# A change to a kernel

A Trainium2 kernel in raw Bass. Each change is traced through the code before it is run; then its result is given, and at the end why.

## The inputs

From the reference program:

~~~python
D_MODEL = 1024
BATCH = 1
SEQ = 4096
DEPTH = 1
DEC_BATCH = 8
DEC_SEQ = 1
PAST_LEN = 1024
PAGE_SIZE = 128
HEAD_DIM = 64
N_FOX_HEADS = 6
W_FOX = N_FOX_HEADS * HEAD_DIM
SSM_GROUP = 16
N_SSM_GROUPS = 24
W_SSM = N_SSM_GROUPS * SSM_GROUP
SSM_STATE = 64
N_MEM_HEADS = 4
W_MEM = N_MEM_HEADS * HEAD_DIM
N_MEM = 256
W_MIX = W_FOX + W_SSM + W_MEM
IN_SIZES = (W_FOX, W_FOX, W_FOX, N_FOX_HEADS, W_FOX, W_SSM, W_SSM, W_MEM, W_MEM)
D_IN = sum(IN_SIZES)
Q_BLOCK = 128
RMS_EPS = 1e-6
POOL_NUM = 5
POOL_DEN = 4
DT_MIN = 1e-3
DT_MAX = 1e-1
FORGET_BIAS_INIT = 2.0
kernel_name = 'hymba_fox_s5_memory_decoder_step'
~~~

The reference program's inputs, by name, type and shape:

~~~text
x_prompt: float32 [1, 4096, 1024]
x_sample: float32 [8, 1, 1024]
mem_prompt: float32 [1, 256, 1024]
cache_k: float32 [1, 80, 128, 6, 64]
cache_v: float32 [1, 80, 128, 6, 64]
cache_logf: float32 [1, 80, 128, 6]
state_ssm: float32 [1, 8, 24, 64, 2]
cache_mem_k: float32 [1, 8, 256, 4, 64]
cache_mem_v: float32 [1, 8, 256, 4, 64]
page_table: int32 [8, 8]
g_norm: float32 [1, 1024]
w_in: float32 [1, 1024, 2822]
b_f: float32 [1, 6]
lam_re: float32 [1, 24, 64]
lam_im: float32 [1, 24, 64]
log_dt: float32 [1, 24]
b_re: float32 [1, 24, 64, 16]
b_im: float32 [1, 24, 64, 16]
c_re: float32 [1, 24, 16, 64]
c_im: float32 [1, 24, 16, 64]
d_skip: float32 [1, 24, 16]
w_glu: float32 [1, 384, 384]
b_glu: float32 [1, 384]
g_mem: float32 [1, 1024]
w_mem_kv: float32 [1, 1024, 512]
w_out: float32 [1, 1024, 1024]
g_final: float32 [1024]
~~~

## The kernel

This version passes the check below. Parts that the changes do not touch are left out, as marked.

~~~python
from contextlib import ExitStack
import concourse.bass as bass
from concourse import mybir
F32 = mybir.dt.float32
F32R = mybir.dt.float32r
BF16 = mybir.dt.bfloat16
I32 = mybir.dt.int32
I64 = mybir.dt.int64
ALU = mybir.AluOpType
ACT = mybir.ActivationFunctionType
AX = mybir.AxisListType
P = 128
D = 1024
T = 4096
HD = 64
# ... lines 16 to 18 left out
KD = D // P
# ... lines 20 to 28 left out
def at(per, i, n):
    return per * (i + 1) + n
# ... lines 31 to 56 left out
def project_prompt(nc, c, x_prompt, w_in, g_norm, k_out, v_out):
    TB = 1024
# ... lines 59 to 73 left out
    NG = KD * 2
# ... lines 75 to 80 left out
    with ExitStack() as s:
        def sb(name, shape, dt=F32):
            return s.enter_context(nc.sbuf_tensor(name, shape, dt))
        def sem(name):
            return s.enter_context(nc.semaphore(name))
# ... lines 86 to 108 left out
        def _(sp):
            with nc.allow_non_contiguous_dma(reason="1024 gains"):
                sp.dma_start(gn[:], g_norm.rearrange("o (k p) -> p (o k)", p=P)).then_inc(g_loaded, 16)
            with sp.Fori(0, NTB) as i:
                sp.wait_ge(lo_done, at(NG, i, 0))
# ... lines 114 to 123 left out
        def _(dve):
            dve.sem_inc(lo_done, NG)
            dve.sem_inc(wlo_done, NSEG)
# ... lines 127 to 137 left out
            with dve.Fori(0, NTB) as i:
# ... lines 139 to 151 left out
                for g in range(NG):
                    k, h = g // 2, g % 2
                    dve.wait_ge(hi_done, NG * i + g + 1)
# ... lines 155 to 160 left out
        def _(pe):
            pe.sem_inc(proj_done, NO)
            with pe.Fori(0, NTB) as i:
                pe.wait_ge(xn_done, NT * (i + 1))
                for g in range(NG):
                    k, h = g // 2, g % 2
                    pe.wait_ge(lo_done, at(NG, i, g - 1))
# ... lines 168 to 171 left out
                pe.wait_ge(lo_done, at(NG, i, NG))
                for n, (si, m, h) in enumerate(outs):
# ... lines 174 to 179 left out
                    for k in range(KD):
                        for xs, ws in ((xhi, whi), (xlo, whi), (xhi, wlo)):
# ... lines 182 to 184 left out
                            elif SEGS[si][0] == "u":
# ... lines 186 to 188 left out
                            last = pe.matmul(dst, lhsT, rhs, start=(k == 0 and ws is whi and xs is xhi),
                                             stop=(k == KD - 1 and ws is wlo))
                    last.then_inc(proj_done, 1)
        @block.scalar
        def _(act):
            act.sem_inc(evac_done, NO)
            for j in range(2):
                act.sem_inc(f_stored[j], fper[j])
            for j in range(4):
                act.sem_inc(t_stored[j], 16 * 4)
            act.sem_inc(u_stored, 16)
            act.wait_ge(g_loaded, 16)
            with act.Fori(0, NTB) as i:
                for g in range(NG):
                    k, h = g // 2, g % 2
                    act.wait_ge(tr_done, NG * i + g + 1)
# ... lines 205 to 207 left out
                for n, (si, m, h) in enumerate(outs):
# ... lines 209 to 225 left out
                    elif name == "u":
# ... lines 227 to 249 left out
def forget_gates(nc, c, b_f, logf_out):
    NT = T // P
    with ExitStack() as s:
        def sb(name, shape, dt=F32):
            return s.enter_context(nc.sbuf_tensor(name, shape, dt))
        def sem(name):
            return s.enter_context(nc.semaphore(name))
# ... lines 257 to 277 left out
        def _(dve):
# ... lines 279 to 285 left out
            done(dve.tensor_scalar(zn[:], z[:], -1.0, None, ALU.mult))
            done(dve.tensor_tensor(za[:], z[:], zn[:], ALU.min))
            done(dve.tensor_scalar(zn[:], z[:], 0.0, None, ALU.min))
            dve.wait_ge(act_step, 2)
            done(dve.tensor_tensor(lf[:], zn[:], sp_[:], ALU.subtract))
            for h in range(NF):
                dve.tensor_tensor_scan(pre[:, h, :], c.ones[:, 0:NT], lf[:, :, h], 0.0, ALU.mult,
                                       ALU.add).then_inc(dve_step, 1)
            dve.memset(prex[:, 0, :], 0.0).then_inc(dve_step, 1)
            dve.wait_ge(dve_step, 12)
            dve.tensor_copy(prex[:, 1:NT, :], pre[:, :, 0:NT - 1].rearrange("p h t -> p t h")).then_inc(dve_step, 1)
            dve.wait_ge(pe_step, 1)
            dve.tensor_scalar(c.negc[:], cum.rearrange("p (t h) -> p h t", h=NF), -1.0, None, ALU.mult
                              ).then_inc(dve_step, 1)
            dve.wait_ge(pe_step, 2)
            dve.tensor_copy(rows[:, 0, :], c.bank[1][:, 0:P]).then_inc(dve_step, 1)
            dve.wait_ge(pe_step, 3)
            dve.tensor_copy(rows[0:NF * NT - P, 1, :], c.bank[2][0:NF * NT - P, 0:P]).then_inc(dve_step, 1)
            dve.wait_ge(dve_step, 16)
            dve.sem_inc(dve_step, 1)
        @block.scalar
        def _(act):
            act.wait_ge(dve_step, 3)
            act.activation(ez[:], za[:], ACT.Exp).then_inc(act_step, 1)
            act.wait_ge(act_step, 1)
            act.activation(sp_[:], ez[:], ACT.Ln, bias=1.0).then_inc(act_step, 1)
        @block.tensor
        def _(pe):
            pe.wait_ge(dve_step, 13)
            pe.matmul(cum, c.upper[:], lf[:].rearrange("p t h -> p (t h)"), start=True, stop=False)
            pe.matmul(cum, c.ones[:], prex[:].rearrange("p t h -> p (t h)"), start=False, stop=True
                      ).then_inc(pe_step, 1)
            pe.wait_ge(dve_step, 14)
            negc = c.negc[:].rearrange("p h t -> p (h t)")
            pe.transpose(c.bank[1][:, 0:P], negc[:, 0:P], c.ident[:]).then_inc(pe_step, 1)
            pe.transpose(c.bank[2][0:NF * NT - P, 0:P], negc[:, P:NF * NT], c.ident[:]).then_inc(pe_step, 1)
def fox_prompt(nc, c, k_out, v_out):
    NB = T // 512
    NT = T // P
    KG = 4
    k_h = k_out.rearrange("l o (t p) h d -> (l o h) p t d", p=P)
    v_h = v_out.rearrange("l o (g t p) h d -> (l o h) g p t d", p=P, t=KG)
    q_h = c.q_t.rearrange("(h d) t -> h d t", d=HD)
    g_h = c.gate_t.rearrange("(h d) t -> h d t", d=HD)
    m_h = c.mix_t.rearrange("(h d) t -> h d t", d=HD)
    c_h = c.negc_rows.rearrange("h (o t) -> h o t", o=1)
    SB, XB, NPRE, TB, OB = 2, 2, 3, 5, 6
    pre = [(b, r, ch, 512 if ch < b else (r + 1) * P) for b in range(NB) for r in range(4) for ch in range(b + 1)]
    pre_end = [4 * (b + 1) * (b + 2) // 2 for b in range(NB)]
    main = [(b, j, max(0, (j - 4 * b) * P)) for b in range(NB) for j in range(4 * b + 4)]
    main_end = [sum(4 * x + 4 for x in range(b + 1)) for b in range(NB)]
    NPR, NMN = len(pre), len(main)
    NG = NT // KG
    LASTB = NB - 1
    QS = 4
    with ExitStack() as s:
        def sb(name, shape, dt=F32):
            return s.enter_context(nc.sbuf_tensor(name, shape, dt))
        def sem(name):
            return nc.alloc_semaphore(name)
        q2 = sb("q2", [P, 2, 512])
        qhi = sb("qhi", [P, QS, 512], F32R)
        qlo = sb("qlo", [HD + 2, QS, 512], F32R)
        qone = sb("qone", [HD + 2, QS, 512], F32R)
        ktok = sb("ktok", [P, NT, HD])
        khl = sb("khl", [P, NT, 2, HD])
        kst = sb("kst", [P, T], F32R)
        kone = sb("kone", [HD + 2, T], F32R)
        vone = sb("vone", [P, NT, P])
        gate = sb("gate_a", [HD, T])
        ncol = sb("ncol", [P, NT])
        p = sb("p", [P, 3, 512])
        pm = sb("pm", [P, 4, NB])
        nm = sb("nm", [P, 2, 4])
        mrow = sb("mrow", [4, 2, P], F32R)
        rec = sb("rec", [HD, 512])
        on = sb("on", [HD, 512])
        og = sb("og", [HD, 2, 512])
        q_in = [sem("q_in0"), sem("q_in1")]
        g_in = [sem(f"g_in{b}") for b in range(NB)]
# ... lines 366 to 372 stand in the diff
        block = s.enter_context(nc.Block())
        def heads(engine, body):
            with engine.Fori(0, NF - 1) as h:
                body(h, False)
            body(NF - 1, True)
        @block.sync
        def _(sp):
            def load_q(h, b):
                sp.dma_start(q2[0:HD, b % 2, :], q_h[h, :, 512 * b:512 * (b + 1)]).then_inc(q_in[b % 2], 16)
                sp.dma_start(q2[HD:P, b % 2, :], q_h[h, :, 512 * b:512 * (b + 1)]).then_inc(q_in[b % 2], 16)
                sp.dma_start(gate[:, 512 * b:512 * (b + 1)], g_h[h, :, 512 * b:512 * (b + 1)]).then_inc(g_in[b], 16)
            def load_vc(h, g):
                sp.dma_start(vone[:, KG * g:KG * (g + 1), 0:HD], v_h[h, g]).then_inc(vc_in[g], 16)
                sp.dma_start(kone[HD + 1:HD + 2, 512 * g:512 * (g + 1)].bitcast(F32), c_h[h, :, 512 * g:512 * (g + 1)]
# ... lines 387 to 393 stand in the diff
            def body(h, last):
                for b in range(NB):
# ... lines 396 to 414 stand in the diff
            load_q(0, 1)
            sp.wait_ge(ones_set, 5)
# ... lines 417 to 422 stand in the diff
        @block.gpsimd
        def _(pool):
            pool.memset(vone[:, :, HD:P], 1.0).then_inc(ones_set, 1)
            pool.wait_ge(ones_set, 1)
            pool.memset(kone[HD:HD + 2, :].bitcast(F32), 1.0).then_inc(ones_set, 1)
            pool.wait_ge(ones_set, 2)
            pool.memset(qlo[HD:HD + 2, :, :].bitcast(F32), 0.0).then_inc(ones_set, 1)
            pool.wait_ge(ones_set, 3)
            pool.memset(qone[HD:HD + 2, :, :].bitcast(F32), 1.0).then_inc(ones_set, 1)
            pool.wait_ge(ones_set, 4)
# ... lines 433 to 439 stand in the diff
            def split_k(h):
                dve.wait_ge(k_in, 16 * (h + 1))
                dve.tensor_copy(khl[:, :, 0, :].bitcast(F32R), ktok[:]).then_inc(khl_done, 1)
                dve.wait_ge(khl_done, 2 * h + 1)
                dve.tensor_tensor(khl[:, :, 1, :].bitcast(F32R), ktok[:], khl[:, :, 0, :], ALU.subtract).then_inc(khl_done, 1)
            def split_q(h, b):
                n, d = 3 * (NB * h + b), b % QS
                dve.wait_ge(q_in[b % 2], 32 * (NB // 2 * h + b // 2 + 1))
                dve.tensor_copy(qhi[:, d, :], q2[:, b % 2, :]).then_inc(q_ready, 1)
                dve.wait_ge(q_ready, n + 1)
                dve.tensor_copy(qone[0:HD, d, :], qhi[0:HD, d, :].bitcast(F32)).then_inc(q_ready, 1)
                dve.tensor_tensor(qlo[0:HD, d, :], q2[0:HD, b % 2, :], qhi[0:HD, d, :].bitcast(F32), ALU.subtract).then_inc(q_ready, 1)
            def k_one(h, g):
                dve.wait_ge(kst_done, NG * h + g + 1)
                dve.tensor_copy(ncol[:, KG * g:KG * (g + 1)], c.negc[:, h, KG * g:KG * (g + 1)]).then_inc(kone_done, 1)
                dve.tensor_copy(kone[0:HD, 512 * g:512 * (g + 1)], kst[0:HD, 512 * g:512 * (g + 1)].bitcast(F32)
                                ).then_inc(kone_done, 1)
            def maxima(h, n0, n1):
                for n in range(n0, n1):
                    b, r, ch, w = pre[n]
                    dve.wait_ge(pre_s, NPR * h + n + 1)
# ... lines 461 to 467 stand in the diff
                        dve.tensor_copy(mrow[:, b % 2, :], c.bank[TB][0:4, 0:P]).then_inc(mrow_done, 1)
            def finish(h, b):
                dve.wait_ge(pv, at(NMN, h, main_end[b]))
                ob = c.bank[OB + b % 2]
                dve.reciprocal(rec[:], ob[HD:P, :]).then_inc(o_rec, 1)
                dve.wait_ge(o_rec, NB * h + b + 1)
                dve.tensor_tensor(on[:], ob[0:HD, :], rec[:], ALU.mult).then_inc(o_norm, 1)
                dve.wait_ge(o_norm, at(NB, h, b + 1))
                dve.wait_ge(g_in[b], 16 * (h + 1))
                dve.wait_ge(o_stored[b % 2], at(16 * NB // 2, h, 16 * (b // 2)))
                dve.tensor_tensor(og[:, b % 2, :], on[:], gate[:, 512 * b:512 * (b + 1)], ALU.mult
# ... lines 479 to 510 stand in the diff
            act.sem_inc(ex, NMN)
            def k_turned(h, g):
                act.wait_ge(ktr, NG * h + g + 1)
                act.activation(kst[:, 512 * g:512 * (g + 1)], c.bank[TB][:], ACT.Copy).then_inc(kst_done, 1)
            def body(h, last):
                for n, (b, j, q0) in enumerate(main):
                    if j == 0:
                        act.wait_ge(kone_done, 2 * (NG * h + b + 1))
                    act.wait_ge(sc, NMN * h + n + 1)
                    act.wait_ge(pv, at(NMN, h, n - 2))
                    act.activation(p[:, n % 3, q0:512], c.bank[n % SB][:, q0:512], ACT.Exp,
                                   bias=ncol[:, j:j + 1]).then_inc(ex, 1)
                    if b == LASTB and not last and j and j % KG == 0:
                        k_turned(h + 1, j // KG - 1)
                if not last:
                    k_turned(h + 1, NG - 1)
            for g in range(NG):
                k_turned(0, g)
            heads(act, body)
        @block.tensor
        def _(pe):
            pe.sem_inc(pv, NMN)
            def turn_k(h, g):
                pe.wait_ge(khl_done, 2 * (h + 1))
                if not (isinstance(h, int) and h == 0 and g == 0):
                    pe.wait_ge(kst_done, NG * h + g)
                for t in range(KG):
                    tr = pe.transpose(c.bank[TB][:, t * P:(t + 1) * P],
                                      khl[:, KG * g + t, :, :].rearrange("p a d -> p (a d)"), c.ident[:])
                tr.then_inc(ktr, 1)
            def maxima_to_rows(h, b, turned):
                pe.wait_ge(nm_done, NB * h + b + 1)
                pe.wait_ge(kst_done, turned)
                pe.transpose(c.bank[TB][0:4, 0:P], nm[:, b % 2, :], c.ident[:]).then_inc(nm_tr, 1)
            def first_pass(h, n0, n1):
                for n in range(n0, n1):
                    b, r, ch, w = pre[n]
                    if r == 0 and ch == 0:
# ... lines 549 to 555 stand in the diff
                                   start=True, stop=True)
                    if ch == b:
                        mm = pe.matmul(bank[:, w - P:w], c.identb[:], c.mask_qk[:], start=False, stop=True,
                                       skip_group_check=True)
                    mm.then_inc(pre_s, 1)
            def weighted(h, n):
                b, j, q0 = main[n]
                pe.wait_ge(ex, at(NMN, h, n + 1))
                if j == 0:
                    pe.wait_ge(o_norm, at(NB, h, b - 1))
                pe.matmul(c.bank[OB + b % 2][:, q0:512], vone[:, j, :], p[:, n % 3, q0:512], start=(j == 0),
                          stop=(j == 4 * b + 3), skip_group_check=True).then_inc(pv, 1)
# ... lines 568 to 576 stand in the diff
                    mm = pe.matmul(bank[:, q0:512], kone[:, j * P:(j + 1) * P], qlo[:, b % QS, q0:512], start=False, stop=True)
                    if j >= 4 * b:
# ... lines 579 to 601 stand in the diff
                if not last:
                    turn_k(h + 1, NG - 1)
            turn_k(0, 0)
            pe.wait_ge(ones_set, 5)
# ... lines 606 to 612 stand in the diff
    NB = T // 512
    MT = NMEM // P
    with ExitStack() as s:
        def sb(name, shape, dt=F32):
            return s.enter_context(nc.sbuf_tensor(name, shape, dt))
        def sem(name):
            return s.enter_context(nc.semaphore(name))
        x = sb("mem_x", [P, MT, D])
        w = sb("mem_w", [P, KD, 2 * WM])
        gm = sb("mem_g", [P, KD])
        xt = sb("mem_xt", [P, KD, NMEM])
        junk = sb("mem_junk", [P, D], BF16)
        ss, rin, rstd = sb("mem_ss", [P, MT]), sb("mem_rin", [P, MT]), sb("mem_rstd", [P, MT])
        kv = sb("mem_kv", [P, MT, 2 * WM])
        kt = sb("mem_kt", [P, 2, NMEM])
        q = sb("mem_q", [P, 2, 2, 512])
        gate = sb("mem_gate", [HD, 2, NM, 512])
        nmax, tot, rtot = sb("mem_nmax", [P, 2, NM]), sb("mem_tot", [P, 2, NM]), sb("mem_rtot", [P, 2, NM])
        p = sb("mem_p", [P, 2, NM, NMEM])
        pn = sb("mem_pn", [P, 2, NM, NMEM])
        pt = sb("mem_pt", [P, 2, NM, MT, 512])
        og = sb("mem_og", [HD, 2, NM, 512])
        loaded, step, powed, pe1 = sem("mem_loaded"), sem("mem_step"), sem("mem_powed"), sem("mem_pe")
        q_in = [sem("mem_q_in0"), sem("mem_q_in1")]
        s_done, max_done, exp_done, norm_done, tr_done, pt_done = (
            sem(n) for n in ("mem_s", "mem_max", "mem_exp", "mem_norm", "mem_tr", "mem_ptd"))
        r_done, o_done, og_done = sem("mem_r"), sem("mem_o"), sem("mem_ogd")
        o_stored = [sem("mem_st0"), sem("mem_st1")]
        kv_stored = sem("mem_kv_stored")
        block = s.enter_context(nc.Block())
        NT = 4
        q_v = c.qm_t.rearrange("(a p) (b t) -> b p a t", p=P, t=512)
        g_v = c.gate_t[WF + WS:D].rearrange("(h d) (b t) -> b d h t", d=HD, t=512)
        m_v = c.mix_t[WF + WS:D].rearrange("(h d) (b t) -> b d h t", d=HD, t=512)
        @block.sync
        def _(sp):
            with nc.allow_non_contiguous_dma(reason="1024 gains"):
                sp.dma_start(gm[:], g_mem.rearrange("o (k p) -> p (o k)", p=P)).then_inc(loaded, 16)
            sp.dma_start(x[:], mem.rearrange("o (t p) d -> p (o t) d", p=P)).then_inc(loaded, 16)
            sp.dma_start(w[:], w_kv.rearrange("o (k p) n -> p (o k) n", p=P)).then_inc(loaded, 16)
            with sp.Fori(0, NB // 2) as i:
                for j in range(2):
                    sp.wait_ge(og_done, at(2 * NM, i, (j - 1) * NM + NM))
                    sp.dma_start(q[:, j], q_v[2 * i + j]).then_inc(q_in[j], 16)
                    sp.dma_start(gate[:, j], g_v[2 * i + j]).then_inc(q_in[j], 16)
        @block.gpsimd
        def _(pool):
            pool.wait_ge(step, MT + 1)
            pool.tensor_tensor(rstd[:], rin[:], c.minus_half[:, 0:MT], ALU.pow).then_inc(powed, 1)
        @block.vector
        def _(dve):
            for sem_ in (og_done,):
                dve.sem_inc(sem_, 2 * NM)
            dve.sem_inc(pt_done, 4 * NT)
            dve.sem_inc(norm_done, 2 * NT * NM)
            dve.wait_ge(loaded, 48)
            for t in range(MT):
                dve.tensor_tensor_reduce(junk[:], x[:, t, :], x[:, t, :], 1.0, 0.0, ALU.mult, ALU.add,
                                         ss[:, t:t + 1]).then_inc(step, 1)
                dve.wait_ge(step, t + 1)
            dve.tensor_scalar(rin[:], ss[:], 1.0 / D, EPS, ALU.mult, ALU.add).then_inc(step, 1)
            dve.wait_ge(powed, 1)
            for t in range(MT):
                dve.tensor_scalar(x[:, t, :], x[:, t, :], rstd[:, t:t + 1], None, ALU.mult).then_inc(step, 1)
            for k in range(KD):
                dve.wait_ge(pe1, k + 1)
                dve.tensor_scalar(xt[:, k, :], c.bank[k % 4][:, 0:NMEM], gm[:, k:k + 1], None, ALU.mult
                                  ).then_inc(step, 1)
            for t in range(MT):
                dve.wait_ge(pe1, KD + t + 1)
                dve.tensor_copy(kv[:, t, :], c.bank[4 + t][:]).then_inc(step, 1)
            dve.wait_ge(pe1, KD + MT + 1)
            dve.tensor_copy(kt[:].rearrange("p a n -> p (a n)"), c.bank[0][:]).then_inc(step, 1)
            def prepare(i, j, t):
                n = 4 * j + t
                for a in range(2):
                    dve.wait_ge(s_done, 16 * i + 2 * n + a + 1)
                    dve.tensor_reduce(nmax[:, t % 2, a:NM:2],
                                      c.bank[2 * (t % 2) + a][:].rearrange("p (h k) -> p h k", h=2), AX.X, ALU.max,
                                      negate=True).then_inc(max_done, 1)
            def finish(i, j, t):
                n = 4 * j + t
                dve.wait_ge(exp_done, at(2 * NT * NM, i, NM * (n + 1)))
                dve.reciprocal(rtot[:, t % 2, :], tot[:, t % 2, :]).then_inc(r_done, 1)
                dve.wait_ge(r_done, 8 * i + n + 1)
                dve.wait_ge(tr_done, at(32, i, 4 * (n - 1)))
                for h in range(NM):
                    dve.tensor_scalar(pn[:, t % 2, h, :], p[:, t % 2, h, :], rtot[:, t % 2, h:h + 1], None,
                                      ALU.mult).then_inc(norm_done, 1)
                for b in range(2):
                    dve.wait_ge(tr_done, at(32, i, 4 * n + 2 * b + 2))
                    dve.tensor_copy(pt[:, j, 2 * b:2 * b + 2, :, t * P:(t + 1) * P],
                                    c.bank[4 + b][:].rearrange("p (h k q) -> p h k q", h=2, k=MT)).then_inc(pt_done, 1)
            with dve.Fori(0, NB // 2) as i:
                for j in range(2):
                    prepare(i, j, 0)
                    for t in range(NT):
                        if t + 1 < NT:
                            prepare(i, j, t + 1)
                        finish(i, j, t)
# ... lines 713 to 719 left out
        def _(act):
            act.sem_inc(exp_done, 2 * NT * NM)
            for j in range(2):
                act.sem_inc(o_stored[j], 16)
# ... lines 724 to 742 left out
        def _(pe):
            pe.sem_inc(tr_done, 32)
# ... lines 745 to 801 left out
        def sem(name):
            return s.enter_context(nc.semaphore(name))
# ... lines 804 to 900 left out
def ssm_constants(nc, c, a):
    with ExitStack() as s:
        def sb(name, shape, dt=F32):
            return s.enter_context(nc.sbuf_tensor(name, shape, dt))
        def sem(name):
            return s.enter_context(nc.semaphore(name))
# ... lines 907 to 969 left out
        def _(dve):
# ... lines 971 to 1075 left out
            dve.sem_inc(ready, 1)
def ssm(nc, c, a, ssm_prompt, ssm_sample):
    NB = 4
    with ExitStack() as s:
        def sb(name, shape, dt=F32):
            return s.enter_context(nc.sbuf_tensor(name, shape, dt))
        def sem(name):
            return s.enter_context(nc.semaphore(name))
# ... lines 1084 to 1137 left out
        def _(dve):
            dve.sem_inc(cg_done, 4)
            dve.sem_inc(small, 2)
            dve.sem_inc(turned, 4)
            dve.sem_inc(toep_done, 2)
# ... lines 1143 to 1196 left out
        def _(act):
            act.sem_inc(sm_done, 2)
            act.sem_inc(ut_done, 2)
            act.sem_inc(y_out, 2)
# ... lines 1201 to 1215 left out
        def _(pe):
            pe.sem_inc(y_done, 2)
# ... lines 1218 to 1266 left out
def sample_attend(nc, c, a):
# ... lines 1268 to 1271 left out
    with ExitStack() as s:
        def sb(name, shape, dt=F32):
            return s.enter_context(nc.sbuf_tensor(name, shape, dt))
        def sem(name):
            return s.enter_context(nc.semaphore(name))
# ... lines 1277 to 1300 left out
        loaded, m_in, p_in, lf_in = sem("at_loaded"), sem("at_m_in"), sem("at_p_in"), sem("at_lf_in")
# ... lines 1302 to 1312 left out
        def _(sp):
# ... lines 1314 to 1316 left out
            sp.dma_start(mk[:], a["cache_mem_k"].rearrange("o b (t p) h d -> p (o b) t (h d)", p=P)).then_inc(m_in, 16)
            sp.dma_start(mv[:], a["cache_mem_v"].rearrange("o b (t p) h d -> p (o b) t (h d)", p=P)).then_inc(m_in, 16)
# ... lines 1319 to 1352 left out
        def _(dve):
# ... lines 1354 to 1359 left out
            dve.sem_inc(k_mul, 2)
# ... lines 1361 to 1389 left out
            dve.wait_ge(m_in, 32)
# ... lines 1391 to 1438 left out
        def _(pe):
            pe.sem_inc(ov, 2)
            pe.sem_inc(o_out, 4)
# ... lines 1442 to 1473 left out
def mix_out(nc, c, a, y_prompt, y_sample):
    NB, TB = T // 512, 512
    NT = TB // P
    NKS = WS // P
    with ExitStack() as s:
        def sb(name, shape, dt=F32):
            return s.enter_context(nc.sbuf_tensor(name, shape, dt))
        def sem(name):
            return s.enter_context(nc.semaphore(name))
# ... lines 1483 to 1564 left out
        def _(dve):
# ... lines 1566 to 1570 left out
            dve.sem_inc(lo_done, KD)
            dve.sem_inc(xo_done, NT)
# ... lines 1573 to 1607 left out
            def project(n, j):
                def finish(t):
                    q = t % 2
                    dve.wait_ge(sq_done, at(NT, n, t + 1))
                    dve.tensor_scalar(rin[:, q:q + 1], ss[:, q:q + 1], 1.0 / D, EPS, M, A_).then_inc(mean_done, 1)
                    dve.wait_ge(rs_done, NT * n + t + 1)
                    dve.scalar_tensor_tensor(xo[:, q], xo[:, q], rstd[:, q:q + 1], gf[:], M, M).then_inc(y_done, 1)
                for t in range(NT):
# ... lines 1616 to 1623 left out
                    if t:
                        finish(t - 1)
                finish(NT - 1)
            schedule(dve, ready, project)
        @block.scalar
        def _(act):
            for j in range(2):
                act.sem_inc(y_st[j], 16 * NT // 2)
            act.sem_inc(hi_done, KD)
            act.sem_inc(sq_done, NT)
# ... lines 1634 to 1670 left out
        def _(pe):
# ... lines 1672 to 1685 left out
            def ready(n, j):
                pe.wait_ge(in_, 64 * n + 64)
                for k in range(NKS):
                    if k == 0:
                        pe.wait_ge(lo_done, at(KD, n, 0))
                    elif k == 2:
# ... lines 1692 to 1776 left out
~~~

## The check

Each version is built for the chip and then run in the instruction-level simulator with its race detector on. The run must end, and the outputs must be finite and agree with the reference within bounds. A version can fail by a data race, a semaphore race, a deadlock, NaN or inf, wrong values, a read of memory that it has not written, or a refusal by the build. The simulator fills memory that was never written with NaN and refuses most reads of bytes that still belong to an earlier tile.

## Change 1, to the kernel above

~~~diff
--- before.py
+++ after.py
@@ -366,7 +366,8 @@
         k_in, ones_set = sem("k_in"), sem("ones_set")
         vc_in = [sem(f"vc_in{g}") for g in range(NG)]
         q_ready, khl_done, ktr, kst_done, kone_done = (sem(n) for n in ("q_ready", "khl_done", "ktr", "kst_done", "kone_done"))
-        pre_s, pre_max, nm_done, nm_tr, mrow_done, m_in = (sem(n) for n in ("pre_s", "pre_max", "nm_done", "nm_tr", "mrow_done", "m_in"))
+        pre_s, pre_max, nm_done, nm_tr, mrow_done = (sem(n) for n in ("pre_s", "pre_max", "nm_done", "nm_tr", "mrow_done"))
+        m_in = [sem("m_in0"), sem("m_in1")]
         sc, ex, pv = sem("scores"), sem("exp_done"), sem("pv_done")
         o_rec, o_norm, o_gated = sem("o_rec"), sem("o_norm"), sem("o_gated")
         o_stored = [sem("o_stored0"), sem("o_stored1")]
@@ -387,7 +388,7 @@
                              ).then_inc(vc_in[g], 16)
             def m_row(h, b):
                 sp.wait_ge(mrow_done, NB * h + b + 1)
-                sp.dma_start(qlo[HD:HD + 1, b % QS, :].bitcast(F32), mrow[:, b % 2, :].bitcast(F32)).then_inc(m_in, 16)
+                sp.dma_start(qlo[HD:HD + 1, b % QS, :].bitcast(F32), mrow[:, b % 2, :].bitcast(F32)).then_inc(m_in[b % 2], 16)
             def store(h, b):
                 sp.wait_ge(o_gated, NB * h + b + 1)
                 sp.dma_start(m_h[h, :, 512 * b:512 * (b + 1)], og[:, b % 2, :]).then_inc(o_stored[b % 2], 16)
@@ -396,19 +397,19 @@
                     if b == 1 and not last:
                         sp.wait_ge(khl_done, 2 * (h + 1))
                         sp.dma_start(ktok[:], k_h[h + 1]).then_inc(k_in, 16)
-                    if b + 2 < NB or not last:
-                        sp.wait_ge(q_ready, 3 * (NB * h + b + 1))
-                        load_q(h + (b + 2) // NB, (b + 2) % NB)
+                    if b + 3 < NB or not last:
+                        sp.wait_ge(q_ready, 3 * (NB * h + b + 2))
+                        load_q(h + (b + 3) // NB, (b + 3) % NB)
                     if b:
                         store(h, b - 1)
-                    if b < LASTB:
-                        m_row(h, b + 1)
+                    if b + 2 < NB:
+                        m_row(h, b + 2)
                 if not last:
                     for g in range(NG):
                         sp.wait_ge(pv, at(NMN, h, main_end[LASTB - 1] + KG * (g + 1)))
                         load_vc(h + 1, g)
-                        if g == 2:
-                            m_row(h + 1, 0)
+                        if g in (2, 5):
+                            m_row(h + 1, g // 3)
                 store(h, LASTB)
             sp.dma_start(ktok[:], k_h[0]).then_inc(k_in, 16)
             load_q(0, 0)
@@ -417,6 +418,9 @@
             for g in range(NG):
                 load_vc(0, g)
             m_row(0, 0)
+            sp.wait_ge(q_ready, 3)
+            load_q(0, 2)
+            m_row(0, 1)
             heads(sp, body)
             for j in range(2):
                 sp.wait_ge(o_stored[j], at(16 * NB // 2, NF, 0))
@@ -433,7 +437,7 @@
             pool.memset(qone[HD:HD + 1, :, :].bitcast(F32), 0.0).then_inc(ones_set, 1)
         @block.vector
         def _(dve):
-            dve.sem_inc(pre_max, NPR)
+            dve.sem_inc(pre_max, 2 * NPR)
             dve.sem_inc(o_norm, NB)
             for j in range(2):
                 dve.sem_inc(o_stored[j], 16 * NB // 2)
@@ -461,7 +465,7 @@
                     dve.tensor_reduce(pm[:, r, ch:ch + 1], c.bank[XB + n % NPRE][:, 0:w], AX.X, ALU.max
                                       ).then_inc(pre_max, 1)
                     if n + 1 == pre_end[b]:
-                        dve.wait_ge(pre_max, at(NPR, h, n + 1))
+                        dve.wait_ge(pre_max, at(NPR, h + 1, n + 1))
                         dve.tensor_reduce(nm[:, b % 2, :], pm[:, :, 0:b + 1], AX.X, ALU.max, negate=True
                                           ).then_inc(nm_done, 1)
                         dve.wait_ge(nm_tr, NB * h + b + 1)
@@ -479,32 +483,38 @@
                                   ).then_inc(o_gated, 1)
             def body(h, last):
                 for b in range(NB):
-                    if b + 2 < NB or not last:
-                        split_q(h + (b + 2) // NB, (b + 2) % NB)
+                    if b + 2 < NB:
+                        first = pre_end[b + 1] + NPRE
+                        maxima(h, pre_end[b + 1], first)
+                        if b:
+                            finish(h, b - 1)
+                        maxima(h, first, pre_end[b + 2])
+                    else:
+                        finish(h, b - 1)
                     if b == 4 and not last:
                         split_k(h + 1)
-                    if b < LASTB:
-                        first = min(pre_end[b] + NPRE, pre_end[b + 1])
-                        maxima(h, pre_end[b], first)
-                        if b:
-                            finish(h, b - 1)
-                        maxima(h, first, pre_end[b + 1])
-                    else:
-                        finish(h, b - 1)
-                        if not last:
-                            k_one(h + 1, 0)
-                            maxima(h + 1, 0, pre_end[0])
-                            for g in range(1, NG):
-                                k_one(h + 1, g)
-                        finish(h, b)
+                    if b == LASTB and not last:
+                        k_one(h + 1, 0)
+                        maxima(h + 1, 0, pre_end[0])
+                        for g in range(1, 4):
+                            k_one(h + 1, g)
+                        maxima(h + 1, pre_end[0], pre_end[1])
+                        for g in range(4, NG):
+                            k_one(h + 1, g)
+                    if b + 3 < NB or not last:
+                        split_q(h + (b + 3) // NB, (b + 3) % NB)
+                finish(h, LASTB)
             split_k(0)
             split_q(0, 0)
             split_q(0, 1)
             dve.wait_ge(ones_set, 5)
             k_one(0, 0)
             maxima(0, 0, pre_end[0])
-            for g in range(1, NG):
+            k_one(0, 1)
+            maxima(0, pre_end[0], pre_end[1])
+            for g in range(2, NG):
                 k_one(0, g)
+            split_q(0, 2)
             heads(dve, body)
         @block.scalar
         def _(act):
@@ -549,7 +559,7 @@
                         pe.wait_ge(q_ready, 3 * (NB * h + b + 1))
                         pe.wait_ge(kone_done, 2 * (NG * h + b + 1))
                         pe.wait_ge(vc_in[b], 32 * (h + 1))
-                    pe.wait_ge(pre_max, at(NPR, h, n - NPRE + 1))
+                    pe.wait_ge(pre_max, at(NPR, h + 1, n - NPRE + 1))
                     q = slice(r * P, (r + 1) * P)
                     bank = c.bank[XB + n % NPRE]
                     mm = pe.matmul(bank[:, 0:w], qone[:, b % QS, q], kone[:, 512 * ch:512 * ch + w],
@@ -568,9 +578,9 @@
             def body(h, last):
                 for n, (b, j, q0) in enumerate(main):
                     if j == 0:
-                        pe.wait_ge(m_in, 16 * (NB * h + b + 1))
-                        n_pre = pre_end[b]
-                        rows_due = b < LASTB
+                        pe.wait_ge(m_in[b % 2], 16 * (NB // 2 * h + b // 2 + 1))
+                        n_pre = pre_end[b + 1] if b + 2 < NB else NPR
+                        rows_due = b + 2 < NB
                     bank = c.bank[n % SB]
                     pe.wait_ge(ex, at(NMN, h, n - SB + 1))
                     pe.matmul(bank[:, q0:512], kst[:, j * P:(j + 1) * P], qhi[:, b % QS, q0:512], start=True, stop=False)
@@ -579,23 +589,26 @@
                         mm = pe.matmul(bank[:, q0:q0 + P], c.identb[:], c.mask_kq[:], start=False, stop=True,
                                        skip_group_check=True)
                     mm.then_inc(sc, 1)
-                    if b < LASTB:
-                        if n_pre == pre_end[b + 1] and rows_due:
-                            maxima_to_rows(h, b + 1, NG * (h + 1))
+                    if b + 2 < NB:
+                        if n_pre == pre_end[b + 2] and rows_due:
+                            maxima_to_rows(h, b + 2, NG * (h + 1))
                             rows_due = False
-                        upto = min(n_pre + (2 if b else 3), pre_end[b + 1])
+                        upto = min(n_pre + (2 if b else 3), pre_end[b + 2])
                         first_pass(h, n_pre, upto)
                         n_pre = upto
-                    elif not last:
+                    elif b == LASTB and not last:
                         if 2 * KG <= j < 3 * KG:
                             first_pass(h + 1, j - 2 * KG, j - 2 * KG + 1)
-                        elif j == 3 * KG:
-                            maxima_to_rows(h + 1, 0, NG * (h + 1) + 2)
-                            pe.wait_ge(mrow_done, NB * (h + 1) + 1)
+                        elif 4 * KG <= j < 6 * KG:
+                            first_pass(h + 1, j - 3 * KG, j - 3 * KG + 1)
+                        elif j in (3 * KG, 6 * KG):
+                            x = j // (3 * KG) - 1
+                            maxima_to_rows(h + 1, x, NG * (h + 1) + j // KG - 1)
+                            pe.wait_ge(mrow_done, NB * (h + 1) + x + 1)
                     if n:
                         weighted(h, n - 1)
-                    if b < LASTB and j == 4 * b + 3 and rows_due:
-                        maxima_to_rows(h, b + 1, NG * (h + 1))
+                    if b + 2 < NB and j == 4 * b + 3 and rows_due:
+                        maxima_to_rows(h, b + 2, NG * (h + 1))
                     if b == LASTB and not last and j and j % KG == 0:
                         turn_k(h + 1, j // KG - 1)
                 weighted(h, NMN - 1)
@@ -606,7 +619,11 @@
             first_pass(0, 0, pre_end[0])
             maxima_to_rows(0, 0, 1)
             pe.wait_ge(mrow_done, 1)
-            for g in range(1, NG):
+            turn_k(0, 1)
+            first_pass(0, pre_end[0], pre_end[1])
+            maxima_to_rows(0, 1, 2)
+            pe.wait_ge(mrow_done, 2)
+            for g in range(2, NG):
                 turn_k(0, g)
             heads(pe, body)
 def memory_prompt(nc, c, mem, g_mem, w_kv, mk_out, mv_out):
~~~

### Trace

1. Hunks in order.
 - `m_in` becomes two semaphores.
 - `m_row` increments `m_in[b % 2]`.
 - SP loads q three blocks ahead (`b + 3`) instead of two, issues `m_row` two ahead, and for the next head issues rows 0 and 1 at g = 2 and 5.
 - The SP prologue adds `load_q(0, 2)` and `m_row(0, 1)`.
 - `pre_max` is seeded with `2 * NPR`, and its waits use `h + 1`.
 - DVE `body` is reordered: maxima of block b+2, `finish(b-1)`, and `split_q(b+3)` last.
 - The DVE prologue adds block 1 maxima and `split_q(0, 2)`.
 - PE runs the first pass of block b+2 inside main block b, and blocks 0 and 1 of the next head inside block 7. Its prologue runs block 1.

2. Numbers: NB = 8, NG = 8, KG = 4, NPR = 144, pre_end = 4, 12, 24, 40, 60, 84, 112, 144. Is the `pre_max` offset consistent? The seed is 288. The wait `at(144, h+1, n-2)` is 144(h+2)+n-2, so for h=0, n=3 it needs 289, which is one reduce done. That is the reduce of n=0, the last user of bank 2+(3%3)=2. For the next head n=0 needs the reduce of n=141 done; 141%3=0 is the same bank. Consistent, and the seed and the waits moved together.

3. Does `split_q(h, b+3)` overwrite a q slot still in use? Slot (b+3)%4 is block b-1's. `finish(h, b-1)` comes earlier in the same DVE body and waits for `pv` at main_end[b-1]. The last weighted matmul follows every score matmul of that block on PE, which the Trainium skill (TensorE) says completes matmuls in program order. b=0 writes slot 3, whose user was block 7 of the previous head; `finish(h, LASTB)` ended that body. b=5, 6, 7 write slots 0, 1, 2, used by 4, 5, 6; each is finished in that body. Closed.

4. Does `load_q` overwrite q2 or gate early? Block b+3 lands in q2 slot (b+1)%2; the wait `3 * (NB * h + b + 2)` means split of b+1 is done. Gate columns for b=5 are block 0 of the next head. SP has already passed `store(h, 3)`, whose `o_gated` covers block 0. For b=0, block 3 of the former head is covered by `store(h, LASTB)`. `q_in` parity has one load pair in flight at a time, since the prior pair of that parity was consumed by the split. Closed.

5. mrow slot and `m_in`. For block b+2 DVE writes mrow slot b%2 after `nm_tr`, which comes from `maxima_to_rows(h, b+2)` inside main b. PE passed `m_in[b % 2]` at 16*(4h+b//2+1) there, so the DMA that read the slot has landed. For the next head, row 0 follows the wait of block 6 and row 1 that of block 7. Two DMAs therefore never share an `m_in` semaphore in flight. The qlo row written for b+2 lies in slot (b+2)%4, last read by block b-2, before that transpose on PE. At the start the pool memset of the row is covered by `sp.wait_ge(ones_set, 5)`.

6. Bank 5 (TB). The transpose for block b+2 overwrites what DVE read for block b+1. What orders them? The old code waited for `m_in` of b first, which followed that copy; now `m_in` of b proves only the copy of row b. An edge that remains is `nm_done` for b+2, incremented by a DVE reduce issued after the copy of b+1. The Trainium skill (PSUM) calls the VectorE queue strict FIFO, and between the copy and that reduce lie at least 16 reduces (block 3) and `dve.wait_ge(pre_max, ...)` for them. In an in-order pipe, a completed later reduce implies the earlier copy finished. Whether the detector counts it so is the residue. For block 2 of a head, an explicit `mrow_done` wait covers row 1. Turning K in block 7 follows `m_in` of block 7, hence the copy of row 7.

7. First-pass quota. Main 0 has 4 trips of 3, which is 12 = pre_end[2]-pre_end[1]. Main 1 has 8 trips of 2, 16 of 16, so its rows go out through `j == 4 * b + 3 and rows_due`. Main 5 has 24 trips, 48 against 32 needed. Block 6 leaves `rows_due` False and takes neither branch. All complete.

8. Deadlock in main b? PE at j=0 issues two first passes, needing only reduces up to the previous block's, then weighted of block b-1's last. DVE reduces three, then `finish(b-1)` needs that weighted. The two (or for b=0 three) scores before it never need a fourth reduce. Weighted j=0 of block b needs `o_norm` through b-2, done in DVE body b-1. Clear.

9. Block 7. j=8..11 run n=0..3; j=12 transposes row 0 with turned = 2, matching turns at j=4 and 8. j=16..23 run n=4..11; j=24 gives x = 1 and turned 5 (turns at 4, 8, 12, 16, 20). DVE does `k_one` 1..3, then maxima 4..11. `k_one` 3 needs the turn at j=16, which follows the single first pass n=4. n=4 needs `kone_done` for group 1 (turned at j=8) and n=1 reduced; both are available. n=7 at j=19 needs the reduce of n=4, which DVE reaches after the j=16 turn. No cycle. SP loads vc group 1 after weighted j=7, before it blocks on row 0 at g=2; at g=5 it blocks until j=24, and nothing earlier needs groups 6 and 7. `k_one(h+1, g)` still waits `kst_done`, and `load_vc` still waits `pv`.

10. Prologue. PE: turn 0, n=0..3, row 0, `mrow_done` 1, turn 1, n=4..11 (needs `kone_done` 4, `q_ready` 6, `vc_in[1]`), row 1 with turned 2, `mrow_done` 2, turns 2..7. DVE matches: `k_one(0,1)` sits before the second maxima. SP's `q_ready` 3 is already due before `load_q(0, 2)`; `split_q(0, 2)` waits `q_in[0]` 64. ACT turns in group order. It runs through.

11. Other operands: `split_k(h+1)` at b=4 now sits after maxima; the transposes of the old khl preceded `kst_done` of group 7, which `k_one` waited on. nm and pm are reused only after `nm_tr`. One extra semaphore is small against the 256 on the core, of which some are reserved.

12. Forecast: the slots, counts and waits shift together. The riskiest access is the row transpose over bank 5 after DVE's previous row copy, closed by `pe.wait_ge(nm_done, NB * h + b + 1)` and DVE's in-order queue. A pass is expected, with a race report there as the main doubt.

Verdict before the run: it passes the check (chance of passing: 77 in 100).

### Result

The version passed the check.

## Why change 1 passed

A near version failed with a semaphore race:

~~~text
SemaphoreRace: PE (I-14750) waits for semaphore $158 m_in >= 16, which can be met by SP (I-2530) (incremented it to 16) and also by SP (I-2536) (incremented it to 32): on hardware the wait may pass after either.
~~~

From that version to this one:

~~~diff
--- before.py
+++ after.py
@@ -367,5 +367,6 @@
         vc_in = [sem(f"vc_in{g}") for g in range(NG)]
         q_ready, khl_done, ktr, kst_done, kone_done = (sem(n) for n in ("q_ready", "khl_done", "ktr", "kst_done", "kone_done"))
-        pre_s, pre_max, nm_done, nm_tr, mrow_done, m_in = (sem(n) for n in ("pre_s", "pre_max", "nm_done", "nm_tr", "mrow_done", "m_in"))
+        pre_s, pre_max, nm_done, nm_tr, mrow_done = (sem(n) for n in ("pre_s", "pre_max", "nm_done", "nm_tr", "mrow_done"))
+        m_in = [sem("m_in0"), sem("m_in1")]
         sc, ex, pv = sem("scores"), sem("exp_done"), sem("pv_done")
         o_rec, o_norm, o_gated = sem("o_rec"), sem("o_norm"), sem("o_gated")
@@ -388,5 +389,5 @@
             def m_row(h, b):
                 sp.wait_ge(mrow_done, NB * h + b + 1)
-                sp.dma_start(qlo[HD:HD + 1, b % QS, :].bitcast(F32), mrow[:, b % 2, :].bitcast(F32)).then_inc(m_in, 16)
+                sp.dma_start(qlo[HD:HD + 1, b % QS, :].bitcast(F32), mrow[:, b % 2, :].bitcast(F32)).then_inc(m_in[b % 2], 16)
             def store(h, b):
                 sp.wait_ge(o_gated, NB * h + b + 1)
@@ -578,5 +579,5 @@
                 for n, (b, j, q0) in enumerate(main):
                     if j == 0:
-                        pe.wait_ge(m_in, 16 * (NB * h + b + 1))
+                        pe.wait_ge(m_in[b % 2], 16 * (NB // 2 * h + b // 2 + 1))
                         n_pre = pre_end[b + 1] if b + 2 < NB else NPR
                         rows_due = b + 2 < NB
~~~

The change issues `m_row` two blocks ahead, so the DMA for row b+1 can be in flight while PE still waits for row b. At the start SP issues `m_row(0, 0)` and `m_row(0, 1)`, with nothing between them that waits for the first one to land: `mrow_done` counts DVE's copy into `mrow`, not the DMA.

With one `m_in`, both DMAs add 16 to the same count. The near version's message says exactly that: PE's wait for `m_in >= 16` can be met by either of two SP increments, to 16 or to 32. They are likely the two prologue rows. The rule comes from the message and from the Trainium skill's DMA page, which asks for one semaphore per in-flight slot because the engines' partial increments of two DMAs can fill a count.

Here `then_inc(m_in[b % 2], 16)` and `pe.wait_ge(m_in[b % 2], 16 * (NB // 2 * h + b // 2 + 1))` split the counts by parity. The next row of the same parity, b+2, needs `mrow_done` for b+2. That follows PE's `maxima_to_rows(h, b + 2, ...)`, issued after PE passed its wait for row b. So each parity has one row in flight.

The trace in hindsight. The forecast was right. Step 5 decided it: it orders same-parity rows through PE's wait and finds that two DMAs "never share an `m_in` semaphore in flight".

Step 4 holds: "one load pair in flight at a time" is right per parity, and its gate case "b=5" agrees with `load_q(h + (b + 3) // NB, (b + 3) % NB)`: 5+3 gives block 0 of the next head. Seeds and waits recount: 288, 289, and main 5's 24 trips of 2 give 48 against 32.

Step 6 rested on a guess, "Whether the detector counts it so is the residue". The pass settles that the checker accepts the bank 5 order; it settles nothing about the chip.

To carry over. When a change issues a DMA one step further ahead, check whether two DMAs that increment one semaphore can now be in flight before the consumer's wait for the first, and whether each has its own count.
